# A change to a kernel

A Trainium2 kernel in Tile. Each change is traced through the code before it is run; then its result is given, and at the end why.

## The inputs

From the reference program:

~~~python
D_MODEL = 1024
BATCH = 1
SEQ = 2048
DEPTH = 2
DEC_BATCH = 1
DEC_SEQ = 512
PAST_LEN = 128
HEAD_DIM = 64
N_HEADS = D_MODEL // HEAD_DIM
N_KV_HEADS = N_HEADS // 4
GROUP = N_HEADS // N_KV_HEADS
ATTN_WIDTH = N_HEADS * HEAD_DIM
KV_WIDTH = N_KV_HEADS * HEAD_DIM
ATTN_IN_WIDTH = 2 * ATTN_WIDTH + 2 * KV_WIDTH
WINDOW = 128
BLOCK = 128
NUM_BUCKETS = 32
MAX_DISTANCE = 128
N_FGROUPS = 4
FGROUP_CH = D_MODEL // N_FGROUPS
FOURIER_WIDTH = D_MODEL
RMS_EPS = 1e-6
N_MIXERS = 2
N_ATTN_LAYERS = (DEPTH + 1) // 2
N_FOURIER_LAYERS = DEPTH // 2
kernel_name = "hybrid_window_gqa_fnet_encoder"
_drawn_inputs = setup_inputs
def setup_inputs(seed: int = 0) -> dict:
    key = jax.random.key(seed)
    ks = jax.random.split(key, 12)
    f32 = jnp.float32
    return {
        "x_prompt": jax.random.normal(ks[0], (BATCH, SEQ, D_MODEL), f32),
        "x_sample": jax.random.normal(ks[1], (DEC_BATCH, DEC_SEQ, D_MODEL), f32),
        "rel_bias": 0.5 * jax.random.normal(ks[2], (NUM_BUCKETS, N_HEADS), f32),
        "attn_norm": 1.0 + 0.02 * jax.random.normal(ks[3], (N_ATTN_LAYERS, D_MODEL), f32),
        "attn_w_in": jax.random.normal(ks[4], (N_ATTN_LAYERS, D_MODEL, ATTN_IN_WIDTH), f32) * D_MODEL ** -0.5,
        "attn_w_out": jax.random.normal(ks[5], (N_ATTN_LAYERS, ATTN_WIDTH, D_MODEL), f32) * ATTN_WIDTH ** -0.5,
        "attn_sink": 0.5 * jax.random.normal(ks[6], (N_ATTN_LAYERS, N_HEADS), f32),
        "fourier_norm": 1.0 + 0.02 * jax.random.normal(ks[7], (N_FOURIER_LAYERS, D_MODEL), f32),
        "fourier_w_gate": jax.random.normal(ks[8], (N_FOURIER_LAYERS, D_MODEL, FOURIER_WIDTH), f32) * D_MODEL ** -0.5,
        "fourier_w_out": jax.random.normal(ks[9], (N_FOURIER_LAYERS, FOURIER_WIDTH, D_MODEL), f32) * FOURIER_WIDTH ** -0.5,
        "final_norm": 1.0 + 0.02 * jax.random.normal(ks[10], (D_MODEL,), f32),
    }
def setup_inputs(seed=0):
    import zlib
    import numpy as np
    out = dict(_drawn_inputs(seed))
    spreads = {}
    factors = {'attn_norm': 8.0, 'attn_sink': 8.0, 'fourier_norm': 36.032, 'final_norm': 8.532}
    for name, (base, spread) in spreads.items():
        noise = np.random.default_rng([zlib.crc32(name.encode()), seed]).standard_normal(out[name].shape)
        drawn = base * np.exp(spread * noise) if base else spread * noise
        out[name] = __import__('jax').numpy.asarray(drawn.astype(out[name].dtype))
    for name, factor in factors.items():
        out[name] = (out[name] * factor).astype(out[name].dtype)
    return out
~~~

## The kernel

This version passes the check below. Parts that the changes do not touch are left out, as marked.

~~~python
import math
from collections import namedtuple
from contextlib import ExitStack
import concourse.bass as bass
from concourse import mybir
from concourse.masks import make_identity
from concourse._compat import with_exitstack
F32 = mybir.dt.float32
F32R = mybir.dt.float32r
BF16 = mybir.dt.bfloat16
I32 = mybir.dt.int32
AF = mybir.ActivationFunctionType
ALU = mybir.AluOpType
PSUM = bass.MemoryType.PSUM
ISSUE = mybir.DependencyInfo(mybir.DependencyClass.NoSync, mybir.DependencyReason.DATA)
DRAM = bass.MemoryType.DRAM
P = 128
D = 1024
SEQ = 2048
# ... lines 20 to 27 left out
LINE = 512
LATE = (8, 9)
AGAIN = (0, 10, 11, 12)
CH = 512
CHUNKS = [(2048, SEQ, T), (0, 0, SEQ), (512, 0, SEQ), (1024, 0, SEQ), (1536, 0, SEQ)]
def f32(ap):
    return ap.bitcast(F32)
@with_exitstack
def encoder(
    ctx, tc, x, xT, w_in, w_out, rel_bias, sink, g0, onehot, w_gate, w_fout, g1, gf, chan, tabs, mirror, y_prompt, y_sample
):
    nc = tc.nc
    PE, ACT, DVE, POOL, SP = nc.tensor, nc.scalar, nc.vector, nc.gpsimd, nc.sync
    cpool = ctx.enter_context(tc.tile_pool(name="cpool", bufs=1))
    main = ctx.enter_context(tc.tile_pool(name="main", bufs=1))
    xp = ctx.enter_context(tc.tile_pool(name="xp", bufs=1))
# ... lines 44 to 50 stand in the diff
    POOL.memset(mhalf, -0.5)
    g0s = cpool.tile([P, KD], F32, name="g0s")
    ACT.dma_start(g0s, g0.rearrange("(k p) -> p k", p=P))
    x1d = dram.tile([T, D], F32, name="x1d")
    s2d = [dram.tile([n, D], F32, name=f"s2d{i}") for i, n in enumerate((SEQ, DEC))]
    odd = dram.tile([3, 2, P, D], F32, name="odd")
    gsd = dram.tile([4, P, D], F32, name="gsd")
    wsd = [dram.tile([P, 2, D], F32R, name=f"wsd{i}") for i in range(28)]
    evd = dram.tile([3, 2, P, D], F32, name="evd")
    sumd = [[dram.tile([P, 2, 512], F32, name=f"sumd{r}_{k}") for k in range(4)] for r in range(2)]
    b21d = [dram.tile([P, 2, 512], F32R, name=f"b21d{k}") for k in range(4)]
    fbd = [dram.tile([P, 2, 512], F32R, name=f"fbd{k}") for k in range(KD)]
# ... lines 63 to 69 stand in the diff
        return main.tile(shape, dtype, align_bytes=LINE, tag="hT", bufs=8, name=name)
    def inv_rms(ss, n, name, place=lambda ins: None):
        inv = main.tile([P, 8], F32, tag="inv", bufs=2, name=name)
        place(DVE.tensor_scalar(inv[:, :n], ss[:, :n], 1.0 / D, EPS, ALU.mult, ALU.add))
        POOL.tensor_tensor(inv[:, :n], inv[:, :n], mhalf[:, :n], ALU.pow)
        return inv
    def matmul3(out, a, b, start, stop, more=False):
        for i, j in ((0, 0), (0, 1), (1, 0)):
            pe(PE.matmul(out, a[i], b[j], start=start and i + j == 0, stop=stop and i == 1, skip_group_check=more))
# ... lines 79 to 85 left out
    def load_w(c, n, name, lo_engine=None, late=None, w32=None):
        w = wp.tile([P, 2, D], F32R, align_bytes=LINE, tag="w", bufs=4, name=f"w{name}")
        if c == 1 and n in AGAIN:
            w32 = xtile([P, D], F32, f"w32{name}")
            SP.dma_start(w32, w_in[n])
            ACT.copy(w[:, 0], w32)
            DVE.tensor_tensor(w[:, 1], w32, f32(w[:, 0]), ALU.subtract)
# ... lines 93 to 99 left out
        ACT.copy(w[:, 0], w32)
        if lo_engine is None:
            for i in range(4):
                cs = slice(i * 256, i * 256 + 256)
                POOL.tensor_tensor(w[:, 1, cs], w32[:, cs], f32(w[:, 0, cs]), ALU.subtract)
        else:
            lo_engine.tensor_tensor(w[:, 1], w32, f32(w[:, 0]), ALU.subtract)
# ... lines 107 to 113 left out
    def seq(engine, ins):
        after(ins, chain.get(engine))
        chain[engine] = ins
        return ins
    def pe(ins):
        return seq(PE, ins) if PE in chain else ins
    def attention_phase():
        with ExitStack() as es:
            ap = es.enter_context(tc.tile_pool(name="attn", bufs=1))
            spsum = es.enter_context(tc.tile_pool(name="spsum", bufs=1, space=PSUM))
            stage.append(lambda name: wp.tile([P, D], F32, align_bytes=LINE, tag="uT", bufs=8, name=name))
            stage.append(lambda name: xtile([P, D], F32, name))
            def stats(c):
                tok, lo_t, hi_t = CHUNKS[c]
                nt = min(640, hi_t - tok) // P
                ss = main.tile([P, 8], F32, tag="ss", bufs=2, name=f"ss{c}")
                xs = []
                def one(i):
                    if i:
                        sq = ACT.activation(xs[i - 1], xs[i - 1], AF.Square, accum_out=ss[:, i - 1 : i])
                        if c > 1:
                            seq(ACT, sq)
                        else:
                            after(sq, last_exp[0])
                    if i < nt:
                        xs.append(xtile([P, D], F32, f"xs{c}_{i}"))
                        after(SP.dma_start(xs[i], x[tok + i * P : tok + (i + 1) * P, :]), last_exp[0])
                return [lambda i=i: one(i) for i in range(nt + 1)] + [
                    lambda: inv_rms(ss, nt, f"inv{c}", lambda ins: seq(DVE, ins) if c > 1 else None)
                ]
            def spread(c, inv, place=None):
# ... lines 145 to 150 left out
                for i0 in range(0, nt, 4):
                    m = min(4, nt - i0)
                    ps = bank(f"ib{c}_{i0}") if place is None else place
                    for i in range(m):
                        PE.transpose(ps[:, i * P : (i + 1) * P], inv[:, i0 + i : i0 + i + 1].to_broadcast([P, P]), ident)
                    ACT.copy(invb[:, i0 * P : (i0 + m) * P], ps[:, : m * P])
                return invb
            def make_h(c, invb, between={}):
# ... lines 159 to 161 left out
                for k in range(KD):
                    if invb is None:
                        if k % 2 == 0:
                            xk2 = wp.tile([P, 2, CH], F32, align_bytes=LINE, tag="uT", bufs=8, name=f"xk{c}_{k}")
# ... lines 166 to 172 left out
                    h = main.tile([P, 2, CH], F32R, align_bytes=LINE, tag="hT", bufs=8, name=f"h{c}_{k}")
                    gk = g0s[:, k : k + 1]
                    hi = ACT.activation(h[:, 0, :], xk[:, :CH], AF.Copy, scale=gk)
                    lo = DVE.scalar_tensor_tensor(h[:, 1, :], xk[:, :CH], gk, f32(h[:, 0, :]), ALU.mult, ALU.subtract)
                    after(hi, last_u[0])
                    after(lo, last_u[1])
# ... lines 179 to 181 left out
                    if n > CH:
                        if k % 4 == 0:
                            hl = ap.tile([P, 4, 2, P], F32R, align_bytes=LINE, tag="qab", bufs=2, name=f"hl{c}_{k}")
                        ACT.activation(hl[:, k % 4, 0], xk[:, CH:], AF.Copy, scale=gk)
                        DVE.scalar_tensor_tensor(
                            hl[:, k % 4, 1], xk[:, CH:], gk, f32(hl[:, k % 4, 0]), ALU.mult, ALU.subtract
# ... lines 188 to 192 left out
            ps = bank("idle")
            for i in range(WARM):
                PE.matmul(ps, idle[:, :P], idle, start=True, stop=True)
            last_u = [None, None]
            wk = wp.tile([P, 2, D], F32R, align_bytes=LINE, tag="w", bufs=4, name="wk0_0")
            wk32 = stage[0]("w32k0_0")
            def half(i):
                cs = slice(i * 512, i * 512 + 512)
                (SP, ACT)[i].dma_start(wk32[:, cs], w_in[8, :, cs])
                return lambda: (
                    tc.keep_in_program_order(ACT.copy(wk[:, 0, cs], wk32[:, cs])),
                    DVE.tensor_tensor(wk[:, 1, cs], wk32[:, cs], f32(wk[:, 0, cs]), ALU.subtract),
# ... lines 205 to 209 left out
            def bias_rows():
# ... lines 211 to 216 left out
                bp = bank("bp")
                PE.matmul(bp[:NH], rb, oh, start=True, stop=True)
                brow = ap.tile([NH, 512], F32, tag="tmp", bufs=2, name="brow")
                DVE.tensor_copy(brow, bp[:NH])
                POOL.dma_start(rowd, brow)
                sk = ap.tile([P, NH], F32, tag="sk", name="sk")
                SP.dma_start(sk, bass.AP(sink.tensor, sink.offset, [[0, P], [1, NH]]))
# ... lines 224 to 230 stand in the diff
                    DVE.memset(s[:, cs], 0.0)
            kall = ap.tile([P, 4, 2, 768], F32R, align_bytes=LINE, name="kwin")
            kwin = [kall[:, g] for g in range(4)]
            vblk = {}
            last_exp, last_evac, last_mul, last_lo = [None], [None], [None], [None]
# ... lines 236 to 239 left out
            def kv_proj(c, hs, halo, norms=None, early=None):
# ... lines 241 to 248 left out
                def evac_k(t, ps, n, wc):
                    ps = scaled(ps, invb, f"k{t}")
                    for j in range(2):
                        kw = kwin[2 * t + j]
                        sp = ps[j * 64 : j * 64 + 64, :n]
                        cs = slice(wc, wc + n)
                        for rows in (slice(0, 64), slice(64, 128)):
                            ACT.copy(kw[rows, 0, cs], sp)
                            DVE.tensor_tensor(kw[rows, 1, cs], sp, f32(kw[rows, 0, cs]), ALU.subtract)
                wk = early or [load_w(c, 8 + t, f"k{c}_{t}", DVE) for t in range(2)]
                def wslice(w, k, c0, n):
                    hi, lo = w[k // 4]
                    ks = slice((k % 4) * 256 + c0, (k % 4) * 256 + c0 + n)
                    return hi[:, ks], lo[:, ks]
                def cols(h, c0, n):
                    return h[0][:, c0 : c0 + n], h[1][:, c0 : c0 + n]
                kps = [spt[1 + t][:, :n] for t in range(2)]
                for k in range(KD):
# ... lines 267 to 273 stand in the diff
                    ACT.copy(kh, ps)
                wv = []
                if norms is not None:
                    wv.append(load_w(c, 10, f"v{c}_0", DVE))
                    inv = norms()
                else:
# ... lines 280 to 285 left out
                for i0 in range(0, len(blocks), 4):
                    group = blocks[i0 : i0 + 4]
                    ps = [bank(f"vp{c}_{i0}_{i}")[:, :256] for i in range(len(group))]
                    for k in range(KD):
                        for i, (src, c0, b) in enumerate(group):
                            matmul3(ps[i], cols(src[k], c0, P), wslice(wv, k, 0, 256), k == 0, k == KD - 1)
                        if norms is not None and k == 4:
                            invb = spread(c, inv, spt[0])
                    for i, (src, c0, b) in enumerate(group):
                        v = ap.tile([P, 4, 2, HD], F32R, align_bytes=LINE, tag="v", bufs=6, name=f"v{c}_{b}")
# ... lines 296 to 301 left out
                        DVE.scalar_tensor_tensor(v[:, :, 1, :], vp, sc, f32(v[:, :, 0, :]), ALU.mult, ALU.subtract)
                        vblk[b] = v
                if norms is not None:
                    for t in range(2):
                        evac_k(t, kps[t], n, own0 + P)
                if halo:
                    pt = bank(f"kht{c}")[:, :256]
# ... lines 309 to 315 stand in the diff
                steps = []
                st = {}
                def fetch():
                    for which, n in (("q", p), ("g", 12 + p)):
                        st["w32" + which] = fetch_w(n, f"{which}{c}_{p}")
                def load():
                    for which, n in (("q", p), ("g", 12 + p)):
                        st[which] = load_w(c, n, f"{which}{c}_{p}", None if p else DVE, w32=st.get("w32" + which))
                def mm(which, k):
                    if k == 0:
                        st["ps" + which] = bank(f"{which}p{c}_{p}")
                    ks = slice(k * P, (k + 1) * P)
                    w = st[which]
                    matmul3(st["ps" + which], (w[0][:, ks], w[1][:, ks]), hs[k], k == 0, k == KD - 1)
                def evac_q():
                    ps = scaled(st["psq"], invb, f"q{p}")
                    qab = ap.tile([P, 2, CH], F32R, align_bytes=LINE, tag="qab", bufs=2, name=f"qab{c}_{p}")
                    seq(ACT, ACT.activation(qab[:, 0], ps, AF.Copy, scale=-0.125))
                    lo = DVE.scalar_tensor_tensor(qab[:, 1], ps, -0.125, f32(qab[:, 0]), ALU.mult, ALU.subtract)
                    seq(DVE, lo)
                    res["q"] = qab
                def evac_g():
                    ps = scaled(st["psg"], invb, f"g{p}")
                    th = ap.tile([P, CH], F32, tag="tmp", bufs=2, name=f"th{c}_{p}")
                    seq(ACT, ACT.activation(th, ps, AF.Tanh, scale=0.5))
                    s = ap.tile([P, CH], F32, tag="s", bufs=2, name=f"s{c}_{p}")
                    seq(DVE, DVE.scalar_tensor_tensor(s, th, 1.0, ps, ALU.add, ALU.mult))
                    res["s"] = s
                def one(which, evac, k):
                    mm(which, k)
                    if k == KD - 1:
                        if c == p == 0 and which == "g":
                            late.append(evac)
                        else:
                            evac()
                for which, evac in (("q", evac_q), ("g", evac_g)):
                    steps += [lambda which=which, evac=evac, k=k: one(which, evac, k) for k in range(KD)]
                return fetch, load, steps
            def attention(c, p, res, uTs):
                tok, lo_t, hi_t = CHUNKS[c]
                g = p // 2
                st = {}
                def start(behind=None):
# ... lines 359 to 364 left out
                    st["bias"] = bt
                    uT = wp.tile([P, 2, CH], F32R, align_bytes=LINE, tag="uT", bufs=8, name=f"uT{c}_{p}")
                    uTs.append((uT[:, 0], uT[:, 1]))
                    st["uT"] = uT
                def sinks():
                    ends = ACT.copy(
                        st["bias"][:, :, 0:386:385], sk[:, 2 * p : 2 * p + 2, None].to_broadcast([P, 2, 2])
                    )
                    if p:
                        seq(ACT, ends)
                def span(b):
                    gb = tok // P + b
                    k0 = 1 if tok + b * P == lo_t else 0
                    k1 = 2 if tok + (b + 1) * P == hi_t else 3
                    return gb, k0, k1
                def scores(b, banks):
                    gb, k0, k1 = span(b)
                    for i, (qp, kp) in enumerate(((0, 0), (0, 1), (1, 0))):
                        for j in range(2):
                            rows = slice(64 * j, 64 * j + 64)
                            pe(PE.matmul(
                                banks[j][:, 2 + k0 * P : 2 + k1 * P],
                                res["q"][rows, qp, b * P : (b + 1) * P],
                                kwin[g][rows, kp, b * P + k0 * P : b * P + k1 * P],
                                start=i == 0,
                                stop=i == 2,
                            ))
                    for j in range(2):
                        st["ps", b, j] = banks[j]
                def edges(b):
                    gb, k0, k1 = span(b)
                    return (1 + k0 * P, 386) if k1 == 3 else (0, 1 + k1 * P)
                def biased(b, j):
                    e0, e1 = edges(b)
                    ps = st.pop(("ps", b, j))
                    s = st[b, j] = ap.tile([P, 388], F32, tag="S", bufs=5, name=f"S{c}_{p}_{b}_{j}")
                    seq(DVE, DVE.tensor_tensor_reduce(
                        out=s[:, e0:e1], in0=ps[:, 1 + e0 : 1 + e1], in1=st["bias"][:, j, 386 - e1 : 386 - e0][:, ::-1],
                        scale=1.0, scalar=3.0e38, op0=ALU.add, op1=ALU.min, accum_out=s[:, 386:387],
                    ))
                def exps(b, j):
                    e0, e1 = edges(b)
                    s = st[b, j]
                    last_exp[0] = seq(ACT, ACT.activation(
                        s[:, e0:e1], s[:, e0:e1], AF.Exp, bias=s[:, 386:387], scale=-1.0, accum_out=s[:, 387:388]
                    ))
                def divide(b, j):
                    gb, k0, k1 = span(b)
                    s = st[b, j]
                    ks, den = slice(1 + k0 * P, 1 + k1 * P), s[:, 387:388]
                    seq(DVE, DVE.reciprocal(den, den))
                    if j > b % 2:
                        seq(ACT, ACT.activation(s[:, ks], s[:, ks], AF.Copy, scale=den))
                    elif c:
                        seq(DVE, DVE.tensor_scalar(s[:, ks], s[:, ks], den, None, ALU.mult))
                    else:
                        seq(DVE, DVE.tensor_scalar(s[:, ks], s[:, ks], den, None, ALU.mult, ALU.add, accum_out=s[:, 386:387]))
                def transp(b):
                    gb, k0, k1 = span(b)
# ... lines 424 to 432 stand in the diff
                                rows = slice(64 * h, 64 * h + 64)
                                pe(PE.transpose(
                                    ps[h][:, kb, j, :], ss[j][rows, 1 + kb * P : 1 + (kb + 1) * P], ident[rows, rows]
                                ))
                def parts(b):
                    gb, k0, k1 = span(b)
                    for h, ps in enumerate(st.pop(("pt", b))):
                        hi, lo = (st["pts"][:, i, b % 2, k0:k1, :, 64 * h : 64 * h + 64] for i in range(2))
                        seq(ACT, ACT.copy(hi, ps[:, k0:k1]))
                        seq(DVE, DVE.tensor_tensor(lo, ps[:, k0:k1], f32(hi), ALU.subtract))
                def av(b):
                    gb, k0, k1 = span(b)[0], span(b)[1], span(b + 1)[2]
                    pts = st.pop("pts")
                    out = st["av"] = bank(f"av{c}_{p}_{b}")
                    by_b = out.rearrange("p (b c) -> p b c", b=2)
                    todo = [(gb, slice(1, 4, 2), by_b), (gb + 1, slice(2, 5, 2), by_b)]
                    if k0 == 0:
                        todo.append((gb - 1, 0, out[:, :256]))
                    if k1 == 3:
                        todo.append((gb + 2, 5, out[:, 256:]))
                    for n, (kb, at, to) in enumerate(todo):
                        v = vblk[kb][:, g].rearrange("p a d -> p (a d)")
                        for part in range(2):
                            pt = pts[:, part].rearrange("p b k h q -> p (b k) (h q)")[:, at]
                            pe(PE.matmul(
                                to, v, pt, start=n == part == 0, stop=part == 1 and n in (1, len(todo) - 1),
                                skip_group_check=n > 1,
                            ))
                def out_evac(b):
                    ps = st.pop("av").rearrange("p (b h q) -> p b h q", b=2, h=2)
                    t2 = ap.tile([64, 2, 2, P], F32, tag="t2", bufs=1, name=f"t2{c}_{p}_{b}")
                    last_evac[0] = seq(ACT, ACT.copy(t2, ps[64:128]))
                    cs = slice(b * P, (b + 2) * P)
                    uT = st["uT"]
# ... lines 467 to 470 left out
                    for j in range(2):
                        seq(DVE, DVE.tensor_tensor(o[64 * j : 64 * j + 64], ps[0:64, :, j], t2[:, :, j], ALU.add))
                    s, hi, lo = (t.rearrange("p (b q) -> p b q", b=2) for t in (res["s"][:, cs], uT[:, 0, cs], uT[:, 1, cs]))
                    eng.tensor_tensor(o, o, s, ALU.mult)
                    def split():
                        up = seq(ACT, ACT.copy(hi, o))
                        low = eng.tensor_tensor(lo, o, f32(hi), ALU.subtract)
# ... lines 478 to 481 left out
                    return split
                return start, sinks, scores, biased, exps, divide, transp, parts, av, out_evac
            def out_proj(c, uTs):
                tok = CHUNKS[c][0]
                steps = []
# ... lines 487 to 493 stand in the diff
                    ws = slice((k % 2) * 512, (k % 2) * 512 + 512)
                    for i in tiles:
                        cs = slice(i * P, (i + 1) * P)
                        a = (uTs[k][0][:, cs], uTs[k][1][:, cs])
                        matmul3(st["ps"][i], a, (hi[:, ws], lo[:, ws]), k == 0, k == KD - 1)
# ... lines 499 to 508 left out
                def places():
                    t = ap.tile([P, 6, 512], F32, align_bytes=LINE, tag="pt", bufs=1, name=f"xrl{c}")
                    spare = [t[:, i] for i in range(6)]
                    for at in [(0, i) for i in range(4)] + [(1, i) for i in range(4)]:
                        ahead[at] = residual(*at, None if at < (0, 3) else spare.pop(0))
                def evac(half):
                    if inner and half == 0:
                        places()
                    for i in range(4):
                        if inner:
                            xt = ahead[half, i]
                        else:
                            xt = residual(half, i, res_tile.pop(0) if res_tile and i == 3 else None)
                        DVE.tensor_tensor(xt, xt, st["ps"][i], ALU.add)
# ... lines 523 to 532 left out
            Heads = namedtuple("Heads", "start sinks scores biased exps divide transp parts av out_evac")
            def pieces(out, a, b, op):
                for i in range(2):
                    cs = slice(i * 256, i * 256 + 256)
                    after(POOL.tensor_tensor(out[:, cs], a[:, cs], b[:, cs], op), last_lo[0])
            def gate_sums(k):
                rows = []
                def load():
                    for r in (2 * k, 2 * k + 1):
                        t = xtile([P, 2, 512], F32, f"w32g{r}")
                        src = w_gate[:, r // 2, :, (r % 2) * 512 : (r % 2) * 512 + 512]
                        after(SP.dma_start(t, src.rearrange("h p c -> p h c")), last_exp[0])
                        rows.append(t)
                def lower():
                    b21 = rows[1][:, 0]
                    t = xtile([P, 2, 512], F32R, f"wB21_{k}")
                    seq(ACT, ACT.copy(t[:, 0], b21))
                    pieces(t[:, 1], b21, f32(t[:, 0]), ALU.subtract)
                    stores.append((f32(b21d[k]), f32(t)))
                def sums():
                    (b11, b12), (b21, b22) = ((t[:, 0], t[:, 1]) for t in rows)
                    pieces(b22, b22, b12, ALU.subtract)
                    pieces(b12, b12, b11, ALU.subtract)
                def more():
                    (b11, b12), (b21, b22) = ((t[:, 0], t[:, 1]) for t in rows)
                    pieces(b11, b11, b22, ALU.add)
                    pieces(b21, b21, b11, ALU.subtract)
                    stores.extend((sumd[r][k], rows[r]) for r in range(2))
                return [load, lower, sums, more]
            def out_sums(k):
                rows = []
                def load():
                    for r in (k, k + 4):
                        t = xtile([P, 2, 512], F32, f"w32e{r}")
                        src = w_fout[:, r // 2, :, (r % 2) * 512 : (r % 2) * 512 + 512]
                        after(SP.dma_start(t, src.rearrange("h p c -> p h c")), last_exp[0])
                        rows.append(t)
                def sums(two):
                    (b11, b12), (b21, b22) = ((t[:, 0], t[:, 1]) for t in rows)
                    if two:
                        pieces(b11, b11, b22, ALU.add)
                        pieces(b21, b21, b11, ALU.subtract)
                    else:
                        pieces(b22, b22, b12, ALU.subtract)
                        pieces(b12, b12, b11, ALU.subtract)
                def split(dst, row, half):
                    src = rows[row][:, half]
                    t = xtile([P, 2, 512], F32R, f"e{k}_{row}{half}")
                    seq(ACT, ACT.copy(t[:, 0], src))
                    pieces(t[:, 1], src, f32(t[:, 0]), ALU.subtract)
# ... lines 583 to 587 left out
            def store():
                while stores:
                    after(SP.dma_start(*stores.pop(0)), last_exp[0])
# ... lines 591 to 593 left out
            EXTRA = {c: dict(zip(AT, gate_sums(c - 1) + out_sums(c - 1))) for c in range(1, 5)}
            for steps in EXTRA.values():
                steps.update({i: store for i in (7, 12, 22, 30, 37)})
            def quarters(place, k):
                t = ready["B", k] = place([P, 2, 512], F32, f"w32B_{k}")
                for half, r in enumerate((2 * k, 2 * k + 1)):
                    after(SP.dma_start(t[:, half], w_gate[half, r // 2, :, (r % 2) * 512 : (r % 2) * 512 + 512]), last_exp[0])
            def ahead():
# ... lines 602 to 604 left out
                def even_odd():
                    t = ready["chan"] = xtile([P, 2, 2, 256], F32R, "chan_sb")
                    src = ready["table"].rearrange("p (a n o) -> p o a n", a=2, o=2)
                    for kk in range(2):
                        for odd in range(2):
                            seq(ACT, ACT.activation(
                                t[:, kk, :, odd * P : (odd + 1) * P], src[:, odd], AF.Copy, scale=-1.0 if kk and odd else 1.0
                            ))
                def rows(i):
# ... lines 614 to 623 left out
                mine = [last, lambda: rows(1), lambda: rows(0), lambda: sums(0), lambda: sums(1), lambda: sums(2),
                        lambda: sums(3), lambda: quarters(htile, 3)]
                steps = dict(zip((42, 45, 48, 52, 56), quarter + [transform, even_odd]))
                steps.update(zip(range(57, 65), mine))
# ... lines 628 to 635 left out
            for c in range(len(CHUNKS)):
# ... lines 637 to 660 left out
                chain.pop(PE, None)
# ... lines 662 to 672 left out
                def extra(i):
                    nonlocal norm_steps, invb, inv
                    if c + 1 < len(CHUNKS):
                        if i == 24:
                            norm_steps = stats(c + 1)
                        if i >= (38 if c else 24) and i % (2 if c else 4) == 0 and norm_steps:
                            inv = norm_steps.pop(0)()
                        elif i == 56:
                            invb = spread(c + 1, inv)
                    if c in EXTRA and i in EXTRA[c]:
                        EXTRA[c][i]()
                    if c == len(CHUNKS) - 1 and i in AHEAD:
# ... lines 685 to 692 stand in the diff
                    behind = None
                    if c == 0 and n in (8, 10):
                        fetches[n // 2 + 2]()
                        behind = last_fetch[0]
                    if n % 2 == 0 and n < 14:
                        at[n // 2 + 1].start(behind)
                    if n % 2 and n // 2 + 2 < 8:
                        loads[n // 2 + 2]()
                    chain.setdefault(PE, None)
# ... lines 702 to 713 stand in the diff
                    if old:
                        for b in range(2):
                            old[0].parts(old[1] + b)
                    if new:
                        for j in range(2):
                            new[0].exps(new[1], j)
                    if split and c:
                        split()
                        split = None
                    if new:
                        if n < 15:
                            for j in range(2):
                                new[0].biased(new[1] + 1, j)
                        while late:
                            late.pop()()
                        new[0].divide(new[1], 0)
                        for j in range(2):
                            new[0].exps(new[1] + 1, j)
                        new[0].divide(new[1], 1)
                        for j in range(2):
                            new[0].divide(new[1] + 1, j)
                    for i in range(quota[2 * n] if n < 15 else 18 - n):
                        (work or op).pop(0)()
# ... lines 737 to 739 left out
                    if old:
                        old[0].av(old[1])
                        split = old[0].out_evac(old[1])
# ... lines 743 to 749 left out
                    for i in range(half):
                        (work or op).pop(0)()
                chain.pop(PE)
                if c == len(CHUNKS) - 1:
                    for i in range(2):
                        op[i]()
                        op[i] = lambda: None
                tail = op
            return tail
# ... lines 759 to 765 stand in the diff
                return fp.tile(shape, dtype, align_bytes=LINE, tag="L", bufs=20, name=name)
            def right(shape, dtype, name):
                return zp.tile(shape, dtype, align_bytes=LINE, tag="R", bufs=16, name=name)
            ch = ready["chan"]
            def zt(name):
                return right([P, D], F32, name)
            def split(t, src, lo_engine=DVE):
                ACT.copy(t[:, 0], src)
                for cs in (slice(0, 256), slice(256, 512)) if lo_engine is POOL else (slice(0, 512),):
                    lo_engine.tensor_tensor(t[:, 1, cs], src[:, cs], f32(t[:, 0, cs]), ALU.subtract)
                return t[:, 0], t[:, 1]
            def split_T(src, name, flip=False):
                out = []
                for hf in range(2):
                    ps = bank(f"tr{name}_{hf}")
                    for k in range(4):
                        c0 = (hf * 4 + k) * P
                        PE.transpose(ps[:, k * P : (k + 1) * P], src[:, c0 : c0 + P], ident)
                    t = main.tile([P, 2, 512], F32R, align_bytes=LINE, tag="hT", bufs=8, name=f"tT{name}_{hf}")
# ... lines 785 to 787 left out
                    hi, lo = (t[:, i].rearrange("p (k q) -> p k q", k=4) for i in range(2))
                    ACT.copy(hi, src4)
                    DVE.tensor_tensor(lo, src4, f32(hi), ALU.subtract)
# ... lines 791 to 793 left out
            def sumsq(src, name):
                ss = main.tile([P, 8], F32, tag="ss", bufs=2, name=f"ss{name}")
                junk = fp.tile([P, 512], F32, tag="c12", bufs=1, name=f"jk{name}").bitcast(BF16)
                ACT.activation(junk, src, AF.Square, accum_out=ss[:, 0:1])
                return inv_rms(ss, 1, f"inv{name}")
            class Pair:
# ... lines 800 to 806 left out
                def norms(self, i):
                    xt = self.x[i]
                    inv = sumsq(xt, f"b{self.ts[i]}")
                    DVE.scalar_tensor_tensor(xt, xt, inv[:, 0:1], gb, ALU.mult, ALU.mult)
                def turn(self, i, hf):
                    name = f"b{self.ts[i]}_{hf}"
                    ps = bank(f"tr{name}")
                    for k in range(4):
                        c0 = (k * 2 + hf) * P
                        PE.transpose(ps[:, k * P : (k + 1) * P], self.x[i][:, c0 : c0 + P], ident)
                    self.ps[i, hf] = ps
                    if (i, hf) != (1, 0):
                        self.A[i, hf] = self.own(ps, name)
                def own(self, src, name):
                    t = htile([P, 2, 512], F32R, f"tT{name}")
                    ACT.copy(t[:, 0], src)
                    DVE.tensor_tensor(t[:, 1], src, f32(t[:, 0]), ALU.subtract)
                    return t[:, 0], t[:, 1]
                def odd(self):
                    ps = self.ps[1, 1]
                    DVE.scalar_tensor_tensor(ps, ps, -2.0, self.F[1], ALU.mult, ALU.add)
                    self.diff = self.own(ps, f"d{self.n}")
                def sums(self, i):
# ... lines 830 to 833 left out
                    if i % 2:
                        ACT.copy(out, ps[1, 0])
                    a, b, op = {
                        1: lambda: (out, ps[1, 1], ALU.add),
                        2: lambda: (F[1], ps[0, 0], ALU.subtract),
                        3: lambda: (ps[0, 0], out, ALU.subtract),
                        4: lambda: (ps[0, 1], F[2], ALU.subtract),
                    }[i]()
                    DVE.tensor_tensor(out, a, b, op)
                def parts(self, i):
                    self.S[i] = split(left([P, 2, 512], F32R, f"S{i}_{self.n}"), self.F[i])
                def z(self, hf):
# ... lines 846 to 848 left out
                    ps = bank(f"z{t}_{hf}")
                    for gg in range(2):
                        gs = slice((hf * 2 + gg) * P, (hf * 2 + gg + 1) * P)
# ... lines 852 to 861 left out
                def z_odd_even(self):
                    t = self.ts[1]
                    self.zs[1] = zt(f"z{t}")
                    for g in range(4):
                        ps = bank(f"z{t}_{g}")
                        for odd, m in enumerate((self.S[1], self.diff)):
                            to = ps[:, odd * 256 : odd * 256 + 256].rearrange("p (a n) -> p a n", a=2)
                            for part in range(2):
                                PE.matmul(
# ... lines 871 to 878 left out
            def prod(out, a, b, ks, first):
                for k in ks:
                    cs = slice(k * P, (k + 1) * P)
                    matmul3(out, (a[0][:, cs], a[1][:, cs]), b[k], first and k == 0, k == 3, not first)
            b21 = []
            def more():
                k = len(b21)
                if k < 4 * len(pairs):
                    t = right([P, 2, 512], F32R, f"b21_{k}")
                    SP.dma_start(f32(t), f32(b21d[k % 4]))
                    b21.append((t[:, 0], t[:, 1]))
            def gates(pr, hooks):
                n, A, S = pr.n, pr.A, pr.S
                W = psum2.tile([P, 512], F32, tag="acc", name=f"W{n}")
                Z = psum2.tile([P, 512], F32, tag="acc", name=f"Z{n}")
                X = psum2.tile([P, 512], F32, tag="acc", name=f"X{n}")
# ... lines 895 to 911 left out
                ACT.copy(c11, W)
# ... lines 913 to 918 left out
                ACT.copy(c22, Z)
# ... lines 920 to 922 left out
                ACT.copy(c12, W)
# ... lines 924 to 946 left out
            def take(w32, k, place, *names):
                for w, half in sorted(zip(names, range(2))):
                    wg[w][k] = split(place([P, 2, 512], F32R, f"w{w}_{k}"), w32[:, half], POOL if w == "N4" else DVE)
            def build(k):
                w32 = right([P, 2, 512], F32, f"w32N_{k}")
                for half in range(2):
                    SP.dma_start(w32[:, half], sumd[1][k][:, half])
                take(w32, k, right, "N4", "T3")
            def tt(out, a, b, op):
                DVE.tensor_tensor(out, a, b, op)
            def radix4(z, name):
                e = zt(f"e{name}")
                tt(e, z[0], z[2], ALU.add)
                tt(z[0], z[0], z[2], ALU.subtract)
                tt(z[2], z[1], z[3], ALU.add)
                tt(z[1], z[1], z[3], ALU.subtract)
                tt(z[3], e, z[2], ALU.subtract)
# ... lines 964 to 968 left out
            pairs = [Pair(2 * gi + i // 2, tiles[i : i + 2]) for gi, tiles in enumerate(order) for i in (0, 2)]
# ... lines 970 to 973 left out
            ACT.dma_start(gb, bass.AP(g1.tensor, g1.offset, [[0, P], [1, D]]))
            split_steps = [("T", k) for k in range(4)] + [("B", k) for k in (3, 0, 1, 2)]
            for i, s in enumerate(tail):
# ... lines 977 to 979 left out
                if i in (4, 5):
                    second((4, 5).index(i) ^ 1)
                if i in (8, 10):
                    pairs[1].norms((8, 10).index(i) ^ 1)
                if 1 <= i < 9:
# ... lines 985 to 990 stand in the diff
                pr.turn(1, 1)
                pr.sums(1)
                pr.odd()
            def turns2(pr):
                pr.turn(0, 0)
                pr.sums(2)
                pr.parts(1)
                pr.turn(0, 1)
                pr.sums(4)
                pr.parts(2)
            def turns3(pr):
                pr.parts(4)
            def turns4(pr):
                pr.sums(3)
                pr.parts(3)
# ... lines 1006 to 1024 left out
            pr.parts(1)
            pr.parts(2)
# ... lines 1027 to 1033 left out
            for n, pr in enumerate(pairs[:-1]):
# ... lines 1035 to 1044 left out
            gfb = fp.tile([P, D], F32, tag="gb", bufs=1, name="gfb")
            SP.dma_start(gfb, bass.AP(gf.tensor, gf.offset, [[0, P], [1, D]]))
            def rows(ap, r):
# ... lines 1048 to 1052 left out
            def gated(name, r, place):
                s2 = place([P, D], F32, f"s2{name}_{r[0]}")
                src, off = (s2d[0], 0) if r[0] < SEQ else (s2d[1], SEQ)
                if r[2] is None:
                    SP.dma_start(s2, rows(src, (r[0] - off, r[1])))
                else:
                    at = bass.IndirectOffsetOnAxis(ap=mir[:, r[2] : r[2] + 1], axis=0)
                    POOL.indirect_dma_start(s2, None, src, at)
# ... lines 1061 to 1063 left out
            def halves_of(name, gr, gs, hf):
                out = []
                for i, g in enumerate((gr, gs)):
                    if g is not None:
                        t = main.tile([P, 2, 512], F32R, align_bytes=LINE, tag="hT", bufs=8, name=f"g{name}_{hf}_{i}")
                        gv = g[:, hf * 512 : hf * 512 + 512]
                        ACT.copy(t[:, 0], gv)
                        DVE.tensor_tensor(t[:, 1], gv, f32(t[:, 0]), ALU.subtract)
                        out.append(t)
                return out
            def position(name, tab, gr, gs, tiles, loads=None, parts=None, between=None):
                s2s, tb = loads or position_loads(name, tab, tiles)
                cs, sn, ns = [(tb[:, 2 * i], tb[:, 2 * i + 1]) for i in range(3)]
                bp = bank(f"B{name}")
                us = [zt(f"u{name}_{i}") for i in range(len(tiles))]
                for hf in range(2):
                    ts = parts[hf] if parts else halves_of(name, gr, gs, hf)
                    if hf and between:
                        between()
                    def acc(out, tabs, c0, n):
                        for i, (w, t) in enumerate(zip(tabs, ts)):
# ... lines 1085 to 1089 left out
                    a = bank(f"A{name}_{hf}")[:, :260].rearrange("p (g c) -> p g c", g=2)
# ... lines 1091 to 1094 left out
                    ACT.copy(uv[0][:, :, 0 : P + 1], a[:, :, 0 : P + 1])
                    re, im = uv[0][:, :, 1:P], b[:, :, 1:P]
                    for v in uv[1:]:
                        ACT.copy(v[:, :, 0 : P + 1 : P], a[:, :, 0 : P + 1 : P])
# ... lines 1099 to 1126 left out
            class Outs:
# ... lines 1128 to 1139 left out
                def own(self, i, hf):
                    t = htile([P, 2, 512], F32R, f"tT{self.n}_{i}{hf}")
                    hi, lo = (t[:, j].rearrange("p (k q) -> p k q", k=4) for j in range(2))
# ... lines 1143 to 1173 left out
                def products(self, hooks, last=False):
# ... lines 1175 to 1198 left out
                    if last:
                        ss = main.tile([P, 8], F32, tag="ss", bufs=2, name="ssl")
# ... lines 1201 to 1228 left out
            def step(*positions):
                new = [t for p in positions for t in position(*p)]
                if pend:
                    finish(*pend.pop(0))
                new = [(split_T(u, f"u{r[0]}", r[2] is not None), r) for u, r in new]
# ... lines 1234 to 1258 left out
            def f_split(k):
                for kk in range(2):
                    t = left([P, 2, 512], F32R, f"wo{2 * k + kk}")
                    src = w32f[k][:, kk]
# ... lines 1263 to 1268 left out
            one = sample(1, (2, 3), (xtile, xtile), (xtile, left), htile)
# ... lines 1270 to 1278 left out
            new = position(*early[0])
# ... lines 1280 to 1287 left out
            new = [(split_T(u, f"u{r[0]}", r[2] is not None), r) for u, r in new]
# ... lines 1289 to 1392 left out
    half, exact = 16, 8
# ... lines 1394 to 1396 left out
def constants():
# ... lines 1398 to 1403 left out
    def parts(a):
        m, e = np.frexp(a)
        hi = np.ldexp(np.round(m * 4096.0) / 4096.0, e)
        return hi.astype(np.float32), (a - hi).astype(np.float32)
# ... lines 1408 to 1414 left out
    for k1 in range(9):
# ... lines 1416 to 1463 left out
~~~

## The check

Each version is built for the chip and then run in the instruction-level simulator with its race detector on. The run must end, and the outputs must be finite and agree with the reference within bounds. A version can fail by a data race, a semaphore race, a deadlock, NaN or inf, wrong values, a read of memory that it has not written, or a refusal by the build. The simulator fills memory that was never written with NaN and refuses most reads of bytes that still belong to an earlier tile. Tile gives a tile its slot at its first write; tiles of one tag take their slots in the order in which the code first writes them, while other ready work may be reordered; a deadlock over slots is found when the kernel is built. The race detector takes semaphore waits and drains, with what follows from them, as order. Queue order serves between TensorE's matmuls and transposes, except in the row-tile case below; on another engine it does not order a compute instruction's write after an earlier compute instruction's read, whatever the distance. It also counts as data races, when nothing orders them, two engines on one PSUM bank and 32-partition quadrant, reads included; two matmuls from different row tiles of one tiling mode into one bank and quadrant; and two Pool instructions in which different Q7 cores both read or both write the same 16 partitions, the cores being counted from each operand's start partition. A wait on an engine's compute instruction covers its earlier compute instructions. Most reads of SBUF or PSUM bytes last written under another tensor's name are refused, padding included.

## Change 1, to the kernel above

~~~diff
--- before.py
+++ after.py
@@ -44,7 +44,8 @@
     wstack = ctx.enter_context(ExitStack())
     wp = wstack.enter_context(tc.tile_pool(name="wp", bufs=1, side="right"))
     dram = ctx.enter_context(tc.tile_pool(name="dram", bufs=1, space=DRAM))
-    psum = ctx.enter_context(tc.tile_pool(name="psum", bufs=5, space=PSUM))
+    pstack = ctx.enter_context(ExitStack())
+    banks = [pstack.enter_context(tc.tile_pool(name="psum", bufs=4, space=PSUM))]
     ident = cpool.tile([P, P], F32, name="ident")
     make_identity(nc, ident)
     mhalf = cpool.tile([P, 8], F32, name="mhalf")
@@ -63,7 +64,7 @@
     ftd = {w: [dram.tile([P, 2, 512], F32R, name=f"f{w}d{k}") for k in range(4)] for w in ("T1", "T2", "T3", "N4")}
     god = {k1: [dram.tile([P, D], F32, name=f"god{k1}_{i}") for i in range(2)] for k1 in (7, 3, 5)}
     def bank(name):
-        return psum.tile([P, 512], F32, tag="bank", name=name)
+        return banks[-1].tile([P, 512], F32, tag="bank", name=name)
     def xtile(shape, dtype, name):
         return xp.tile(shape, dtype, align_bytes=LINE, tag="x", bufs=4, name=name)
     def htile(shape, dtype, name):
@@ -224,7 +225,7 @@
                 DVE.tensor_scalar(sk, sk, -1.0, None, ALU.mult)
                 return rowd, sk
             spt = []
-            for i in range(3):
+            for i in range(4):
                 spt.append(spsum.tile([P, 512], F32, name=f"spt{i}"))
             def zeros(s):
                 for cs in (slice(0, 2), slice(386, 388)):
@@ -267,7 +268,7 @@
                     for t in range(2):
                         matmul3(kps[t], wslice(wk, k, t * P, P), cols(hs[k], own0, n), k == 0, k == KD - 1)
                 if halo:
-                    ps = bank(f"kh{c}")[:, :256]
+                    ps = spt[3][:, :256]
                     for k in range(KD):
                         matmul3(ps, halo[k], wslice(wk, k, 0, 256), k == 0, k == KD - 1)
                     kh = ap.tile([P, 256], F32, tag="tmp", bufs=2, name=f"kh{c}")
@@ -309,7 +310,7 @@
                     for t in range(2):
                         PE.transpose(pt[:, t * P : t * P + P], kh[:, t * P : t * P + P], ident)
                         evac_k(t, pt[:, t * P : t * P + P], P, CH + P)
-                for t in range(3):
+                for t in range(4):
                     zeros(spt[t])
                 return invb
             def qg_proj(c, p, hs, res, invb=None):
@@ -424,9 +425,10 @@
                     ss = [st.pop((b, j)) for j in range(2)]
                     if b % 2 == 0:
                         st["pts"] = ap.tile([P, 2, 2, 3, 2, P], F32R, align_bytes=LINE, tag="pt", bufs=1, name=f"pts{c}_{p}_{b}")
-                    ps = st["pt", b] = [
-                        bank(f"pt{c}_{p}_{b}_{h}")[:, :384].rearrange("p (k j q) -> p k j q", k=3, j=2) for h in range(2)
-                    ]
+                    ps = [bank(f"pt{c}_{p}_{b}_{h}")[:, :384] for h in range(2 - b % 2)]
+                    if b % 2:
+                        ps.append(spt[0][:, 2:386])
+                    ps = st["pt", b] = [t.rearrange("p (k j q) -> p k j q", k=3, j=2) for t in ps]
                     for j in range(2):
                         for kb in range(k0, k1):
                             for h in range(2):
@@ -487,7 +489,8 @@
                 st = {}
                 def mm(half, k, tiles):
                     if k == 0 and 3 in tiles:
-                        st["ps"] = (spt if half == 0 else []) + [bank(f"op{c}_{half}_{i}") for i in range(3 * (1 - half), 4)]
+                        own = [bank(f"op{c}_{half}_{i}") for i in range(3 if half else 1)]
+                        st["ps"] = own + spt[:1] if half else spt[1:] + own
                     if k % 2 == 0 and 3 in tiles:
                         st["w", k // 2] = load_w(c, 20 + half * 4 + k // 2, f"o{c}_{half}_{k}")
                     hi, lo = st["w", k // 2]
@@ -685,8 +688,6 @@
                         AHEAD[i]()
                     if c == 0 and i % 8 == 3 and 1 <= i // 8 < 3:
                         load_w(0, LATE[i // 8 - 1], f"late{i // 8}", late=last_exp[0])
-                fourth = bank(f"s{c}")
-                zeros(fourth)
                 for n in range(17):
                     new = (at[n // 2], 2 * (n % 2)) if n < 16 else None
                     old = (at[(n - 1) // 2], 2 * ((n - 1) % 2)) if n else None
@@ -702,12 +703,13 @@
                     if new:
                         new[0].scores(new[1], spt[:2])
                     if old:
-                        for b in range(2):
-                            old[0].transp(old[1] + b)
+                        old[0].transp(old[1])
                     if new:
                         for j in range(2):
                             new[0].biased(new[1], j)
-                        new[0].scores(new[1] + 1, (spt[2], spt[0] if n else fourth))
+                        new[0].scores(new[1] + 1, spt[2:])
+                    if old:
+                        old[0].transp(old[1] + 1)
                     if n == 15:
                         for j in range(2):
                             new[0].biased(new[1] + 1, j)
@@ -759,7 +761,7 @@
     def fourier_phase(tail):
         with ExitStack() as es:
             fp = es.enter_context(tc.tile_pool(name="four", bufs=1, reuse_waits="tile"))
-            psum2 = es.enter_context(tc.tile_pool(name="psum2", bufs=3, space=PSUM, reuse_waits="tile"))
+            psum2 = es.enter_context(tc.tile_pool(name="psum2", bufs=3, space=PSUM, side="right", reuse_waits="tile"))
             gb = fp.tile([P, D], F32, tag="gb", bufs=1, name="g1b")
             mir = fp.tile([P, 8], I32, name="mir")
             def left(shape, dtype, name):
@@ -985,6 +987,8 @@
                     w, k = split_steps[i - 1]
                     take(ready[w, k], k, left, *{"T": ("T2", "T1"), "B": ("B11", "B22")}[w])
             wstack.close()
+            pstack.close()
+            banks.append(es.enter_context(tc.tile_pool(name="psum3", bufs=5, space=PSUM, reuse_waits="tile")))
             zp = es.enter_context(tc.tile_pool(name="zp", bufs=1, side="right", reuse_waits="tile"))
             def turns1(pr):
                 pr.turn(1, 0)
~~~

### Trace

**Step 1. Hunks in order.**
- H1: pool `psum` goes from 5 to 4 bufs, held in `banks` under `pstack`.
- H2: `bank()` draws from `banks[-1]`, tag "bank".
- H3: `spt` has 4 tiles of [P,512] F32, one bank each.
- H4: the halo K projection goes into `spt[3][:, :256]`.
- H5: `zeros` covers `spt[0..3]`.
- H6: for odd `b`, h=1 transposes go into `spt[0][:, 2:386]`.
- H7: `out_proj` half 0 uses `spt[1:] + own` (1 bank); half 1 uses `own` (3 banks) `+ spt[:1]`.
- H8: `fourth` and its `zeros` are removed.
- H9: `transp(old+1)` moves after `biased(new)`; second scores go to `spt[2:]`.
- H10: `psum2` takes `side="right"`.
- H11: `pstack.close()`, then `psum3` with 5 bufs.

**Step 2. Bank count.** The Trainium skill's "PSUM — Partial Sum Buffer" gives 8 banks per partition. Attention: 4 + 4 = 8. Fourier start: `psum` 4 + `psum2` 3 = 7 once `spsum` closes. After H11: 5 + 3 = 8. `psum2` sits on the right, so `psum` is alone on the left when `pstack` closes it. Each phase fits.

**Step 3. Do four "bank" slots suffice in the loop?** Trip n≥1 in program order: `transp(old)` takes 2, `transp(old+1)` takes 1, and one q/g accumulator may be open from `mm(which, 0)` until its evac at `k == KD - 1`. That is 4. `parts` reads the three pt banks, after which `av` takes one.
- n=0: no pt banks. For c=p=0 the g bank stays until `late.pop()()`, and work steps follow it.
- A q/g bank is released by its evac before the next `k == 0` asks for one.
- In `kv_proj`, V groups take at most 4 banks. `spread` uses `spt[0]` when `norms` is set, and `kh` no longer takes a slot. `kht` follows the V evacuation.
- `spread(c + 1, inv)` at i=56 takes a bank with `place=None` and releases it at its `ACT.copy`. The calls to `extra` are left out.

On the printed lines the peak equals the pool size.

**Step 4. Do the op steps inside trips 15 and 16 overflow?** `quota[2 * n] if n < 15 else 18 - n` pops 3 steps at n=15 and 2 at n=16. These are half-0 `mm` steps, which hold 1 bank across trips. At n=16: 1 op + 3 pt = 4, and `av` comes after `parts`. `places()` reuses tag "pt" in SBUF, which the diff leaves alone. Half 1 needs 3 banks while half 0's single bank may await evac: 4, with no fifth request.

**Step 5. Do op accumulators collide with scores or transposes?** Before, half 0 owned `spt[0..2]`. Now it owns `spt[1..3]`, and n=16's `transp(old+1)` writes `spt[0]`, which is outside that set. At n=15 the last readers of `spt[1]` (`biased(new, 1)`) and of `spt[2]`, `spt[3]` (under `if n == 15`) precede the work pops, so Tile orders the matmuls after those reads. Half 1 writes `spt[0]` after n=16's `parts` read it. No open group is overwritten.

**Step 6. Order on `spt[0]` in a middle trip (n=5).** The sequence is `scores(b, spt[:2])` writing cols 2+k0·128 to 2+k1·128, `biased(b, 0)` reading on DVE, `transp(old+1)` writing 2:386, and `parts` reading on ACT then DVE. Trip 6's scores then write again. All accesses are on one tile, so RAW and WAR dependencies are traced, and ACT against DVE on the bank is serialised as a same-bank pair within a tensor. The `seq` chains follow the same program order, so every edge points forward and no cycle forms.

**Step 7. Row tiles into one bank?** The scores with j=0 write `spt[0]` from `rows = slice(0, 64)`. The h=1 transposes write it from `rows = slice(64, 128)`. These are different row tiles, which the same Trainium skill page warns cannot share a bank at once; queue order does not serve.
- Scores to transpose: the transpose waits on `biased(b, 0)` (WAR), and that DVE instruction waited on the last score matmul. The semaphore chain covers the earlier matmuls too.
- Column overlap: `biased` reads `1+e0 : 1+e1`. With k0=0, k1=3 that is 2:387. With k0=1 it is 130:387, against transposes at 2+kb·128 with kb from `old+1`'s span. For odd b, k0=0, so kb=0 writes cols 2:66 and 66:130 (j=0,1), by the layout k·128 + j·64.
- For c=0 or 1 and b=0, `biased` reads only 130:387 while the first transpose writes 2:66, with no address overlap. The bank is still shared by DVE and PE within one tensor, so Tile serialises that pair by bank, and the wait arrives anyway.
- Transpose to next scores: the scores wait on `parts`' reads of `ps[:, k0:k1]`, which waited on the transposes.

Both directions pass through a cross-engine wait, which is what the move in H9 buys.

**Step 8. Are the zero columns kept?** `zeros` clears 0:2 and 386:388. `edges` reads col 386 (k1=3) or col 1 (k1=2). The transposes stay within 2:386. H4 writes `spt[3][:, :256]` and destroys cols 0:2, but `for t in range(4): zeros(spt[t])` runs at the end of `kv_proj`, after `ACT.copy(kh, ps)`. The op matmuls of chunk c overwrite all 512 columns; the next chunk's `zeros` restores them, provided the op evacs precede it. Lines 637–660 are left out. The k1=2 case is b=3, odd, now `spt[2]`, `spt[3]`, both zeroed. No read of unwritten bytes appears at c=0.

**Step 9. Does the halo projection clash with the previous tail?** `kps` uses `spt[1]`, `spt[2]`, which held half-0 accumulators in both versions; `spt[3]` holds tile 2 of the same half and is freed by the same `evac(0)`. `spt[0]` holds half-1 tile 3. It is written in `kv_proj` only by `spread(..., spt[0])` when `norms` is set, and by `zeros`. Whether `evac(1)` precedes `zeros` lies in omitted lines.

**Step 10. The last tail crosses a pool boundary.** `tail = op` is returned, the `with ExitStack()` closes `spsum`, and `fourier_phase` runs `for i, s in enumerate(tail)`. Half 1's `st["ps"] = own + spt[:1]` now touches `spt[0]` after that close. Is this new? Half 0 already used `spt`: at least 5 steps inside the trips and `op[0]`, `op[1]` run before the return. The list of op steps (lines 523–532) and the call between the phases are left out, so the printed lines do not show whether half 0 ends before the close. `attention_phase` returns from inside the `with`, which is left at that return; `spsum` is entered on `es`. Half-1 steps cannot all fall within those few pops: the loop tests `i` up to 10.

**Step 11. Following that access.** Half 1's `mm(1, 0, …)` writes `spt[0]`, a tile of a closed pool, for the last chunk. Before the change half 1 used four `bank()` tiles from the long-lived pool, and the two forced steps `op[0]`, `op[1]` finish the `spt` users before the close. The new line has no `inner` or last-chunk condition. `psum2` with `side="right"` takes banks 5–7 and `spt[0]` is bank 4, so no bytes are shared; the access is still to a tile whose pool has released it.

**Step 12. Weighing.** Slots, row tiles and zero columns close. The open item is the write and read of `spt[0]` after `spsum` closes. The placement of `psum2` leaves bank 4 without another owner until H11, which follows the tail loop. A refusal would rest on builder behaviour that is not shown, and the Trainium skill does not say. The riskiest access is that one, closed in memory terms by `side="right"`. The forecast is a pass, with a refusal at build a close second.

Verdict before the run: it passes the check (chance of passing: 50 in 100).

### Result

The version passed the check. It also gave the right result on a Trainium2 chip.

## Why change 1 passed

A near version failed with a data race:

~~~text
PsumBankConflict: PSUM bank conflict (core 0): PE WRITE(pt0_0_0_2_647) and the earlier PE WRITE(pt0_0_0_2_647) both use PSUM bank 1, partitions 0-31, and nothing orders them: the earlier instruction is PE instruction #264 and engine PE is only synchronized with PE instructions through #233. PSUM collision: two Tensor Engine matmuls from different row tiles (stationary operands at SBUF partitions 64 and 0, tiling mode 64x128) write the same PSUM bank quadrant (partitions 0-127 and 0-127) without ordering. The PE array runs different row tiles of one tiling mode concurrently; on trn2 this is NRT error 1004 (PSUM_COLLISION) at 4 or more fp32 columns per matmul and silently wrong sums at 1-2 col [cut]
~~~

From that version to this one (the hunks that bear on the fault; one other is left out):

~~~diff
--- before.py
+++ after.py
@@ -421,35 +421,26 @@
                     else:
                         seq(DVE, DVE.tensor_scalar(s[:, ks], s[:, ks], den, None, ALU.mult, ALU.add, accum_out=s[:, 386:387]))
-                def units(b):
-                    k0, k1 = span(b)[1], span(b + 1)[2]
-                    return 2 * k0, 6 + 2 * k1
                 def transp(b):
-                    u0, u1 = units(b)
-                    ss = {(i, j): st.pop((b + i, j)) for i in range(2) for j in range(2)}
-                    st["pts"] = ap.tile([P, 2, 2, 3, 2, P], F32R, align_bytes=LINE, tag="pt", bufs=1, name=f"pts{c}_{p}_{b}")
-                    ps = st["pt"] = [bank(f"pt{c}_{p}_{b}_{h}") for h in range(3)]
-                    def one(u, h):
-                        i, kb, j = u // 6, u // 2 % 3, u % 2
-                        rows = slice(64 * h, 64 * h + 64)
-                        n = u - u0
-                        out = ps[h][:, n * 64 : n * 64 + 64] if n < 8 else ps[2][:, (n - 8) * P + 64 * h : (n - 8) * P + 64 * h + 64]
-                        pe(PE.transpose(out, ss[i, j][rows, 1 + kb * P : 1 + (kb + 1) * P], ident[rows, rows]))
-                    upper = list(range(u0, u1))
-                    for a, z in zip(upper, upper[8:] + upper[:8]):
-                        one(a, 0)
-                        one(z, 1)
+                    gb, k0, k1 = span(b)
+                    ss = [st.pop((b, j)) for j in range(2)]
+                    if b % 2 == 0:
+                        st["pts"] = ap.tile([P, 2, 2, 3, 2, P], F32R, align_bytes=LINE, tag="pt", bufs=1, name=f"pts{c}_{p}_{b}")
+                    ps = [bank(f"pt{c}_{p}_{b}_{h}")[:, :384] for h in range(2 - b % 2)]
+                    if b % 2:
+                        ps.append(spt[0][:, 2:386])
+                    ps = st["pt", b] = [t.rearrange("p (k j q) -> p k j q", k=3, j=2) for t in ps]
+                    for j in range(2):
+                        for kb in range(k0, k1):
+                            for h in range(2):
+                                rows = slice(64 * h, 64 * h + 64)
+                                pe(PE.transpose(
+                                    ps[h][:, kb, j, :], ss[j][rows, 1 + kb * P : 1 + (kb + 1) * P], ident[rows, rows]
+                                ))
                 def parts(b):
-                    u0, u1 = units(b)
-                    ps = st.pop("pt")
-                    flat = st["pts"].rearrange("p a b k j q -> p a (b k j) q")
-                    for h in range(3):
-                        if h < 2:
-                            src = ps[h].rearrange("p (u q) -> p u q", u=8)
-                            hi, lo = (flat[:, i, u0 : u0 + 8, 64 * h : 64 * h + 64] for i in range(2))
-                        else:
-                            src = ps[2][:, : (u1 - u0 - 8) * P].rearrange("p (u q) -> p u q", q=P)
-                            hi, lo = (flat[:, i, u0 + 8 : u1] for i in range(2))
-                        seq(ACT, ACT.copy(hi, src))
-                        seq(DVE, DVE.tensor_tensor(lo, src, f32(hi), ALU.subtract))
+                    gb, k0, k1 = span(b)
+                    for h, ps in enumerate(st.pop(("pt", b))):
+                        hi, lo = (st["pts"][:, i, b % 2, k0:k1, :, 64 * h : 64 * h + 64] for i in range(2))
+                        seq(ACT, ACT.copy(hi, ps[:, k0:k1]))
+                        seq(DVE, DVE.tensor_tensor(lo, ps[:, k0:k1], f32(hi), ALU.subtract))
                 def av(b):
                     gb, k0, k1 = span(b)[0], span(b)[1], span(b + 1)[2]
@@ -718,9 +709,12 @@
                             new[0].biased(new[1], j)
                         new[0].scores(new[1] + 1, spt[2:])
+                    if old:
+                        old[0].transp(old[1] + 1)
                     if n == 15:
                         for j in range(2):
                             new[0].biased(new[1] + 1, j)
                     if old:
-                        old[0].parts(old[1])
+                        for b in range(2):
+                            old[0].parts(old[1] + b)
                     if new:
                         for j in range(2):
~~~

The change leaves four "bank" slots, so the probability transposes need one more home. The risk is the rule in the Trainium skill's "PSUM — Partial Sum Buffer", which the check and the message repeat: different row tiles must not write one bank unordered, and TensorE queue order does not cover them.

The near version packed both row tiles into one tile: for `n >= 8`, `out` is `ps[2][:, (n - 8) * P + 64 * h : ...]` for h=0 and h=1. `one(a, 0)` and `one(z, 1)` only space them apart on PE. The message names that tile, `pt0_0_0_2`, with stationary operands at partitions 64 and 0.

This version gives each row tile of the transposes its own PSUM tile: `ps[h]` is a `bank()` tile or, for odd `b` and h=1, `spt[0][:, 2:386]`. `spt[0]` also takes the j=0 scores from rows 0:64. `old[0].transp(old[1] + 1)` stands after `biased(new[1], j)`, so the transposes wait on a DVE read that waited on those scores, and the next scores wait on the reads in `parts`. `st["ps"] = own + spt[:1] if half else spt[1:] + own` keeps the half-0 group, open across n=15 and 16, out of `spt[0]`. The simulator passed, and one chip run gave right values.

The trace in hindsight. Step 7 decided it: row tiles on `spt[0]` are separated by DVE and ACT waits. Step 11 has no support in print for "the two forced steps `op[0]`, `op[1]` finish the `spt` users before the close": half 0 runs over 8 values of k and `evac(0)` then reads `spt`, while `18 - n` and the forced steps account for only 3 + 2 + 2 = 7 of the pops or calls before the return. Steps 4 and 10 leave out the pops of `for i in range(half)`, whose count is not printed, so their 5 steps inside the trips are only a lower bound. Step 11's banks 4 and 5–7 were inferred, not printed. Steps 3, 8, 9 and 10 rested on left-out lines. The result settles slot count, zero columns and the closed-pool doubt.

To carry over. When PE transposes or matmuls are repacked into fewer PSUM banks, list for each PSUM tile the start partitions (here 0 or 64) of the operands that write it. Any tile in which two row tiles of one tiling mode write one bank and quadrant needs a wait or an explicit drain between those writes; spacing them on the PE queue is not order.
